# A change to a kernel

A Trainium2 kernel in Tile. Each change is traced through the code before it is run; then its result is given, and at the end why.

## The inputs

From the reference program:

~~~python
D_MODEL = 1024
BATCH = 1
SEQ = 512
DEPTH = 2
HEAD_DIM = 64
BLK = 128
GRID_W = 64
WIN_HEADS = 4
WIN_KV_HEADS = 2
WINDOW = 128
MLA_HEADS = 4
MLA_Q_RANK = 256
MLA_KV_RANK = 128
MLA_NOPE = 64
MLA_ROPE = 32
MLA_V = 64
AX_HEADS = 4
AX_KV_HEADS = 2
DIFF_HEADS = 4
DIFF_QK = 32
DIFF_V = 64
A_COLS = (WIN_HEADS + 2 * WIN_KV_HEADS) * HEAD_DIM
B_COLS = MLA_Q_RANK + MLA_KV_RANK + MLA_ROPE
C_COLS = (AX_HEADS + 2 * AX_KV_HEADS) * HEAD_DIM
D_COLS = DIFF_HEADS * (4 * DIFF_QK + DIFF_V)
N_IN = A_COLS + B_COLS + C_COLS + D_COLS
D_MIX = WIN_HEADS * HEAD_DIM + MLA_HEADS * MLA_V + AX_HEADS * HEAD_DIM + DIFF_HEADS * DIFF_V
D_FF = 2816
ROPE_BASE = 10000.0
NORM_EPS = 1e-5
NEG_INF = -1e30
kernel_name = "hybrid_parallel_heads_deepnorm_encoder"
_drawn_inputs = setup_inputs
def setup_inputs(seed: int = 0) -> dict:
    key = jax.random.key(seed)
    ks = jax.random.split(key, 20)
    f32 = jnp.float32
    beta = (8 * DEPTH) ** -0.25
    def nrm(k, shape, scale):
        return jax.random.normal(k, shape, f32) * scale
    return {
        "x": nrm(ks[0], (BATCH, SEQ, D_MODEL), 1.0),
        "w_in": nrm(ks[1], (DEPTH, D_MODEL, N_IN), D_MODEL ** -0.5),
        "win_sink": nrm(ks[2], (DEPTH, WIN_HEADS), 0.5),
        "mla_q_norm": 1.0 + nrm(ks[3], (DEPTH, MLA_Q_RANK), 0.02),
        "mla_w_uq": nrm(ks[4], (DEPTH, MLA_Q_RANK, MLA_HEADS * (MLA_NOPE + MLA_ROPE)), MLA_Q_RANK ** -0.5),
        "mla_kv_norm": 1.0 + nrm(ks[5], (DEPTH, MLA_KV_RANK), 0.02),
        "mla_w_ukv": nrm(ks[6], (DEPTH, MLA_KV_RANK, MLA_HEADS * (MLA_NOPE + MLA_V)), MLA_KV_RANK ** -0.5),
        "ax_q_norm": 1.0 + nrm(ks[7], (DEPTH, HEAD_DIM), 0.02),
        "ax_k_norm": 1.0 + nrm(ks[8], (DEPTH, HEAD_DIM), 0.02),
        "diff_lambda": nrm(ks[9], (DEPTH, 4, DIFF_QK), 0.1),
        "diff_subln": 1.0 + nrm(ks[10], (DEPTH, DIFF_V), 0.02),
        "w_out": nrm(ks[11], (DEPTH, D_MIX, D_MODEL), beta * D_MIX ** -0.5),
        "ffn_w_gu": nrm(ks[12], (DEPTH, 2, D_MODEL, 2 * D_FF), D_MODEL ** -0.5),
        "ffn_w_down": nrm(ks[13], (DEPTH, 2, D_FF, D_MODEL), beta * D_FF ** -0.5),
        "ln_g": 1.0 + nrm(ks[14], (DEPTH, 3, D_MODEL), 0.02),
        "ln_b": nrm(ks[15], (DEPTH, 3, D_MODEL), 0.02),
    }
def setup_inputs(seed=0):
    import zlib
    import numpy as np
    out = dict(_drawn_inputs(seed))
    spreads = {}
    factors = {'win_sink': 8.0,
     'mla_q_norm': 8.0,
     'mla_kv_norm': 8.0,
     'ax_q_norm': 8.0,
     'ax_k_norm': 8.0,
     'diff_lambda': 4.214,
     'diff_subln': 8.0}
    for name, (base, spread) in spreads.items():
        noise = np.random.default_rng([zlib.crc32(name.encode()), seed]).standard_normal(out[name].shape)
        drawn = base * np.exp(spread * noise) if base else spread * noise
        out[name] = __import__('jax').numpy.asarray(drawn.astype(out[name].dtype))
    for name, factor in factors.items():
        out[name] = (out[name] * factor).astype(out[name].dtype)
    return out
~~~

## The kernel

This version passes the check below. Parts that the changes do not touch are left out, as marked.

~~~python
import collections
import math
from contextlib import ExitStack
import numpy as np
import concourse.bass as bass
import concourse.tile as tile
from concourse import mybir
from concourse._compat import with_exitstack
F32 = mybir.dt.float32
F32R = mybir.dt.float32r
AF = mybir.ActivationFunctionType
ALU = mybir.AluOpType
AX = mybir.AxisListType
PSUM = bass.MemoryType.PSUM
P = 128
DM = 1024
S = 512
NT = S // P
DEPTH = 2
FF = 2816
NC = FF // P
KD = DM // P
ALPHA = (2 * DEPTH) ** 0.25
EPS = 1e-5
A0, B0, C0, D0 = 0, 512, 928, 1440
INV_A = 1.0 / ALPHA
FD = DM // 2
ROPE_SCALE = 96 ** -0.5
def shape_constants():
# ... lines 30 to 35 left out
    inv = (10000.0 ** (-np.arange(0, 32, 2, dtype=np.float64).astype(f).astype(np.float64) / 32)).astype(f)
    def cs(pos):
        ang = pos.astype(f)[:, None] * inv[None, :]
        ang = ang.astype(f).astype(np.float64)
        return np.cos(ang).astype(f), np.sin(ang).astype(f)
# ... lines 41 to 48 left out
    nat = lambda t: np.ascontiguousarray(t.reshape(NT, P, -1).transpose(1, 0, 2).reshape(P, -1)).astype(f)
    qs = f(ROPE_SCALE)
    cos_bt = np.ascontiguousarray(np.tile((cos_b * qs).T, (4, 1))).astype(f)
    sin_bt = np.ascontiguousarray(np.tile((sin_b * qs).T, (4, 1))).astype(f)
# ... lines 53 to 62 left out
def tile_encoder(ctx: ExitStack, tc: tile.TileContext, d: dict, out: bass.AP):
    nc = tc.nc
    ve, se, ge, te = nc.vector, nc.scalar, nc.gpsimd, nc.tensor
    def pool(name, bufs=1, **kw):
        return ctx.enter_context(tc.tile_pool(name=name, bufs=bufs, **kw))
    cst, st, raw, whi, wlo, blk, sm = (pool("cst"), pool("state"), pool("raw"), pool("whi"), pool("wlo"),
                                       pool("blk"), pool("small"))
    ps = pool("ps", 2, space=PSUM)
    RAW, WB = 3, 4
    BUFS = {"v": 8, "st": 8, "kr": 1, "hl": 10, "nat": 4, "tb": 3, "o": 2, "od": 1, "o2": 2, "p": 6, "oT": 8}
    NPT = 4
    LAG = 3
    BUDGET = {"C": 2.4, "D": 2.95, "A": 2.95, "B": 1.4, None: 2.95}
    HURRY = 30
    NA = 3
    def load(dst, src):
        nc.sync.dma_start(dst, src)
    def block(tag, name, dt=F32, width=512):
        return blk.tile([P, width], dt, tag=tag, name=name, bufs=BUFS[tag])
    BANKS = {"s": 2, "pt": 2, "pj": 3, "pv": 1}
    def bank(tag, name):
        return ps.tile([P, 512], F32, tag=tag, name=name, bufs=BANKS[tag])
    def bank4(tag, name):
        return bank(tag, name).rearrange("p (t c) -> p t c", c=P)
    pe = [0.0]
    def tr(o, a):
        te.transpose(o, a, ident)
        pe[0] += P / 2400.0
    const = {}
    for n in ("ident", "nd_d", "nd_a", "scales"):
        t = cst.tile(list(d[n].shape), F32, name=n)
        const[n] = t
    load(const["ident"], d["ident"])
    ident = const["ident"]
    mhalf = cst.tile([P, 24], F32, name="mhalf")
    ve.memset(mhalf, -0.5)
    x = [st.tile([P, DM], F32, name=f"x{t}") for t in range(NT)]
    xT = {}
    def new_xT():
        for hl in "hl":
            for g in range(2):
                xT[hl, g] = st.tile([P, 4, 512], F32R, tag="xT", name=f"xT{hl}{g}", bufs=4)
    def xk(hl, k, sl=slice(0, 512)):
        return xT[hl, k // 4][:, k % 4, sl]
    def to_xT(t):
        for g in range(2):
            b = bank4("pt", "xtp")
            for k in range(4):
                tr(b[:, k], x[t][:, (4 * g + k) * P:(4 * g + k + 1) * P])
            h = xT["h", g][:, :, t * P:(t + 1) * P]
            se.copy(h, b)
            ve.tensor_tensor(xT["l", g][:, :, t * P:(t + 1) * P], b, h.bitcast(F32), op=ALU.subtract)
    def wsplit(r, n, view, lo=None, pieces=1):
        h = whi.tile([P, DM], F32R, tag="h", name="wh", bufs=WB)
        l = wlo.tile([P, DM], F32R, tag="l", name="wl", bufs=WB)
        return split_into(h, l, r, n, view, lo, pieces)
    def split_into(h, l, r, n, view, lo, pieces):
        for i in range(pieces):
            q = slice(i * n // pieces, (i + 1) * n // pieces)
            if 2 * i % pieces == 0:
                w = slice(q.start, q.start + n // min(2, pieces))
                se.copy(h[:, w], r[:, w])
            (lo or ve).tensor_tensor(l[:, q], r[:, q], h[:, q].bitcast(F32), op=ALU.subtract)
        return view(h), view(l)
    def unit_rows(src, lo=None):
        r = raw.tile([P, DM], F32, tag="r", name="wr", bufs=RAW)
        load(r, src)
        return wsplit(r, DM, lambda a: a, lo)
    def unit_cols(srcs, lo=None, pieces=1, early=False):
        r = raw.tile([P, DM], F32, tag="r", name="wr", bufs=RAW)
        k = srcs[0].shape[1]
        n = sum(s.shape[2] for s in srcs)
        v = lambda a: a[:, :k * n].rearrange("p (k n) -> p k n", k=k)
        c = 0
        for s in srcs:
            load(v(r)[:, :, c:c + s.shape[2]], s)
            c += s.shape[2]
        if early:
            h, l = (blk.tile([P, DM], F32R, tag="pt", name="we", bufs=NPT) for _ in range(2))
            return split_into(h, l, r, k * n, v, lo, pieces)
        return wsplit(r, k * n, v, lo, pieces)
    def cols_of(w):
        return w.rearrange("(k p) f -> p k f", p=P)
    def mm(o, a, b, start, stop, **kw):
        te.matmul(o, a, b, start=start, stop=stop, **kw)
        n = 1
        for w in b.shape[1:]:
            n *= w
        pe[0] += n / 2400.0
    def proj_t(b, wh, wl, tok=slice(0, S)):
        b = b[:, tok]
        for k in range(KD):
            mm(b, wh[:, k], xk("h", k, tok), k == 0, False)
            mm(b, wh[:, k], xk("l", k, tok), False, False)
        for k in range(KD):
            mm(b, wl[:, k], xk("h", k, tok), False, k == KD - 1)
    def evac_high(b, h, scale=None):
        if scale is None:
            se.copy(h, b)
        else:
            se.activation(h, b, AF.Identity, scale=scale)
    def evac_low(b, h, l, scale=None):
        if scale is None:
            ve.tensor_tensor(l, b, h.bitcast(F32), op=ALU.subtract)
        else:
            ve.scalar_tensor_tensor(l, b, scale, h.bitcast(F32), op0=ALU.mult, op1=ALU.subtract)
    def evac(b, h, l, scale=None):
        evac_high(b, h, scale)
        evac_low(b, h, l, scale)
    def gain_tiles(l, i):
        out_ = []
        for n in range(2):
            for w in ("ln_g", "ln_b"):
                t = block("hl", w)
                load(t, d[w][l, i, n * FD:(n + 1) * FD].partition_broadcast(P))
                out_.append(t)
        return out_
    def layer_norm(t, accs, c, gb, shared=False):
        stt = sm.tile([P, 2, 6], F32, tag="bn", name="bn", bufs=2)
        xs = [x[t][:, n * FD:(n + 1) * FD] for n in range(2)]
        for n in range(2):
            ve.scalar_tensor_tensor(xs[n], accs[n], c * INV_A, xs[n], op0=ALU.mult, op1=ALU.add)
        for n in range(2):
            ve.bn_stats(stt[:, n], xs[n])
        mv = sm.tile([P, 2], F32, tag="mv", name="mv", bufs=2)
        ve.bn_aggr(mv, stt)
        rs = sm.tile([P, 2], F32, tag="rs", name="rs", bufs=2)
        ge.tensor_scalar(rs[:, 0:1], mv[:, 1:2], 1.0, EPS * INV_A * INV_A, op0=ALU.mult, op1=ALU.add)
        ge.tensor_tensor(rs[:, 1:2], rs[:, 0:1], mhalf[:, 0:1], op=ALU.pow)
        both = range(1 if shared else 2)
        for n in both:
            ve.scalar_tensor_tensor(xs[n], xs[n], mv[:, 0:1], gb[2 * n], op0=ALU.subtract, op1=ALU.mult)
        if shared:
            ge.tensor_scalar(rs[:, 0:1], mv[:, 0:1], rs[:, 1:2], -1.0, op0=ALU.mult, op1=ALU.mult)
            se.activation(xs[1], xs[1], AF.Identity, bias=rs[:, 0:1], scale=rs[:, 1:2])
            ge.tensor_tensor(xs[1], xs[1], gb[2], op=ALU.mult)
            ge.tensor_tensor(xs[1], xs[1], gb[3], op=ALU.add)
        for n in both:
            ve.scalar_tensor_tensor(xs[n], xs[n], rs[:, 1:2], gb[2 * n + 1], op0=ALU.mult, op1=ALU.add)
    TAIL = 4
    FSLOTS = ([("v", 1)] * 8 + [("st", 1)] * 8 + [("nat", 1)] * 4 + [("tb", 1)] * 2 + [("p", 1)] * 4 + [("pt", 2)] * NPT
              + [("hl", 1)] * 5 + [("oT", 1)] * 8)
    def h_tiles():
        q = list(FSLOTS)
        while q:
            tag, n = q.pop(0)
            if n == 2:
                t = blk.tile([P, 2, 512], F32R, tag="pt", name="hp", bufs=NPT)
                yield t[:, 0], t[:, 1]
            else:
                yield block(tag, "hh", F32R), block(q.pop(0)[0], "hl", F32R)
    def ffn(l, f, last):
        wgu = cols_of(d["ffn_w_gu"][l, f])
        wd = d["ffn_w_down"][l, f]
        H = []
        homes = h_tiles()
        def gu_unit(c, gu, lo=None, pieces=1, early=False):
            return unit_cols([wgu[:, :, gu * FF + c * P:gu * FF + (c + 1) * P]], lo, pieces, early)
        def hidden(c, gate, up):
            s = block("o", "silu")
            se.activation(s, gate, AF.Silu)
            ve.tensor_tensor(s, s, up, op=ALU.mult)
            hh, hl = next(homes)
            se.copy(hh, s)
            ge.tensor_tensor(hl, s, hh.bitcast(F32), op=ALU.subtract)
            H.append((hh, hl))
        first = [(c, gu) for gu in range(2) for c in range(2)]
        banks = {cg: bank(("pj", "s")[cg[1]], "gu") for cg in first}
        toks = slice(0, 256), slice(256, 512)
        units = {}
        def open_units(cgs):
            for cg in cgs:
                units[cg] = gu_unit(*cg, *((ge, 4) if cg[0] else (ve, 2)), cg[1] == 0)
        def open_proj(tok, cgs):
            for cg in cgs:
                proj_t(banks[cg], *units[cg], tok)
        if opening:
            opening.pop(0)()
            open_units(first[:2])
            open_proj(toks[0], first[:1])
            opening.pop(0)()
            open_units(first[2:])
            open_proj(toks[0], first[1:2])
            open_proj(toks[1], first[:2])
            for tok in toks:
                open_proj(tok, first[2:])
        else:
            open_units(first)
            for tok in toks:
                open_proj(tok, first)
        gb = gain_tiles(l, 2 * f)
        if opening:
            opening.pop(0)()
        for c in range(2):
            hidden(c, banks[c, 0], banks[c, 1])
        for c in range(2, NC):
            bs = []
            for gu in range(2):
                w = gu_unit(c, gu)
                bs.append(bank(("pj", "s")[gu], "gu"))
                proj_t(bs[gu], *w)
            hidden(c, *bs)
        acc = [[bank(tag, f"acc{t}{n}") for n, tag in enumerate(two)]
               for t, two in enumerate((("pt", "pt"), ("pv", "pj"), ("pj", "pj"), ("s", "s")))]
        def down(t, c, w, ns=range(2)):
            wh, wl = w
            hh, hl = H[c]
            tt = slice(t * P, (t + 1) * P)
            for n in ns:
                sl = slice(n * FD, (n + 1) * FD)
                mm(acc[t][n], hh[:, tt], wh[:, sl], c == 0, False)
                mm(acc[t][n], hl[:, tt], wh[:, sl], False, False)
                mm(acc[t][n], hh[:, tt], wl[:, sl], False, c == NC - 1)
        for c in range(NC - TAIL):
            w = unit_rows(wd[c * P:(c + 1) * P])
            for t in range(NT):
                down(t, c, w)
        ws = [unit_rows(wd[c * P:(c + 1) * P]) for c in range(NC - TAIL, NC)]
        if not last:
            new_xT()
        for t in range(NT):
            for n in range(2):
                for i in range(TAIL):
                    down(t, NC - TAIL + i, ws[i], (n,))
            layer_norm(t, acc[t], 0.5, gb, last and t == NT - 2)
            if last:
                for n in range(2 if t == NT - 1 else 1):
                    sl = slice(n * FD, (n + 1) * FD) if t == NT - 1 else slice(0, DM)
                    load(out[0, t * P:(t + 1) * P, sl], x[t][:, sl])
            else:
                to_xT(t)
    def shifted(dst, src):
        load(dst.bitcast(F32), src.bitcast(F32))
    def v_tiles(tag="v"):
        return [block(tag, f"v{kb}", F32R).rearrange("p (h c) -> p h c", c=P) for kb in range(NT)]
    def v_evac(vt, src, n, dup=1, lo=None):
        s3 = src.rearrange("p (h c) -> p h c", c=64)
        for par in range(2):
            dst = vt[:, par::2]
            sv = s3[:, par::2] if dup == 1 else s3
            hs = dst[:, :, 64 * par:64 * par + 64]
            ve.tensor_copy(hs, sv)
            (lo or ge).tensor_tensor(dst[:, :, 64 - 64 * par:128 - 64 * par], sv, hs.bitcast(F32), op=ALU.subtract)
    def settle(tag, o, width):
        c = block(tag, "nat", F32, width)
        se.copy(c, o[:, :width])
        return c
    def stat():
        return sm.tile([P, 4], F32, tag="l4", name="l4", bufs=14)
    def keys_of(i, band):
        return (max(0, i - 1), min(NT, i + 2)) if band else (0, NT)
    def rms_pow(dst, ss, n, k):
        ge.tensor_scalar(dst, ss, 1.0 / n, EPS, op0=ALU.mult, op1=ALU.add)
        ge.tensor_tensor(dst, dst, mhalf[:, :k], op=ALU.pow)
    def up(o, wh, wl, src):
        n = len(src)
        for k in range(n):
            mm(o, wh(k), src[k][0], k == 0, False)
            mm(o, wh(k), src[k][1], False, False)
        for k in range(n):
            mm(o, wl(k), src[k][0], False, k == n - 1)
    class Head:
        def __init__(self, gn, j, par, scores, v_of, slope=None, band=False, sink=None):
            self.gn, self.j, self.par, self.scores, self.v_of = gn, j, par, scores, v_of
            self.slope, self.band, self.sink = slope, band, sink
    class Block:
        def __init__(self, head, i):
            self.h, self.i = head, i
            self.k0, self.k1 = keys_of(i, head.band)
            self.n = (self.k1 - self.k0) * P
    def scores_of(b):
        b.sb = []
        for score in b.h.scores:
            sb = bank("s", "sc")[:, :b.n]
            score(sb, b.i, slice(b.k0 * P, b.k1 * P))
            b.sb.append(sb)
# ... lines 339 to 353 left out
    def exp_of(b):
        h = b.h
        for w, (sb, p) in enumerate(zip(b.sb, b.p)):
            src, sign = (sb, 1.0) if h.slope is None else (p, -1.0)
            se.activation(p, src, AF.Exp, bias=b.m[:, w:w + 1], scale=sign, accum_out=b.l[:, w:w + 1])
        if h.sink:
            se.activation(b.l[:, 2:3], b.m[:, 0:1], AF.Exp, bias=h.sink[1], scale=1.0)
    def factors_of(b):
        h, l = b.h, b.l
        if h.sink:
            ve.tensor_tensor(l[:, 0:1], l[:, 0:1], l[:, 2:3], op=ALU.add)
        if len(b.p) == 1:
            ve.reciprocal(l[:, 3:4], l[:, 0:1])
            ge.tensor_scalar(b.p[0], b.p[0], l[:, 3:4], 1.0, op0=ALU.mult, op1=ALU.mult)
        else:
            ve.reciprocal(l[:, 2:3], l[:, 1:2])
            ve.reciprocal(h.r8[:, b.i, h.par:h.par + 1], l[:, 0:1])
            ge.tensor_scalar(l[:, 3:4], l[:, 2:3], l[:, 0:1], h.nlam, op0=ALU.mult, op1=ALU.mult)
    def combine(b):
        ge.tensor_scalar(b.p[1], b.p[1], b.l[:, 3:4], 1.0, op0=ALU.mult, op1=ALU.mult)
        ge.tensor_tensor(b.p[0], b.p[0], b.p[1], op=ALU.add)
    def turn(b):
        h = b.h
        if b.i % 2 == 0:
            h.pts = [blk.tile([P, NT, 256], F32R, tag="pt", name=f"pt{hl}", bufs=NPT) for hl in "hl"]
        b.pts = h.pts
        b.tb = bank4("pt", "ptb")
        for kb in range(b.k0, b.k1):
            tr(b.tb[:, kb], b.p[0][:, (kb - b.k0) * P:(kb - b.k0 + 1) * P])
    def turned_high(b):
        e = b.i % 2
        b.ph, b.pl = (t[:, b.k0:b.k1, e * P:(e + 1) * P] for t in b.pts)
        se.copy(b.ph, b.tb[:, b.k0:b.k1])
    def turned_low(b):
        ve.tensor_tensor(b.pl, b.tb[:, b.k0:b.k1], b.ph.bitcast(F32), op=ALU.subtract)
    def values(b):
# ... lines 390 to 398 left out
        for part in range(2):
            for kb, q in work:
                mm(h.pv[:, 256 * j + q.start:256 * j + q.stop], h.v_of(kb), b.pts[part][:, kb, q], j == 0 and n == 0,
                   n == 2 * len(work) - 1, skip_group_check=True)
                n += 1
    def join(h, o2):
        main = slice(64 * h.par, 64 * h.par + 64)
        small = slice(64 - 64 * h.par, 128 - 64 * h.par)
        se.copy(o2[main], h.pv[small])
        ve.tensor_tensor(o2[main], o2[main], h.pv[main], op=ALU.add)
    def mixer(l):
        win = cols_of(d["w_in"][l])
        negsink = sm.tile([P, 4], F32, tag="sink", name="sink", bufs=1)
        nsink = sm.tile([P, 4], F32, tag="nsink", name="nsink", bufs=1)
# ... lines 413 to 420 left out
        le = sm.tile([P, 4], F32, tag="le", name="le", bufs=1)
# ... lines 422 to 427 left out
        gd = sm.tile([P, 2], F32, tag="gd", name="gd", bufs=1)
        for hh in range(2):
# ... lines 430 to 456 left out
        EARLY = 4
        raws, parts_of, state = {}, {}, {"load": 0, "split": 0, "free": 0}
        ON_POOL = (5, 6, 7)
        NOW = 9
        side = collections.deque()
        def lo_of(i):
            return ve if i not in ON_POOL else ge
        def sorted_parts(u, h, lo, views, src):
            for a, b_ in views:
                def f(a=a, b_=b_):
                    se.copy(a(h), b_(src))
                    ge.tensor_tensor(a(lo), b_(src), a(h).bitcast(F32), op=ALU.subtract)
                side.append((u, f))
        def split_early(i, r):
            hs, ls = [], []
            for which, keep in ((0, hs), (1, ls)):
                if i < 2:
                    t = blk.tile([P, 2, 512], F32R, tag="pt", name="we", bufs=NPT)
# ... lines 475 to 482 left out
        def split_later(u, r, n, view):
            h = whi.tile([P, DM], F32R, tag="h", name="wh", bufs=WB)
            lo = wlo.tile([P, DM], F32R, tag="l", name="wl", bufs=WB)
            eng, w = (ve, 512) if state["split"] - 1 not in ON_POOL else (ge, 256)
            for c0 in range(0, n, w):
                def f(c0=c0):
                    if c0 % 512 == 0:
                        q = slice(c0, min(c0 + 512, n))
                        se.copy(h[:, q], r[:, q])
                    q = slice(c0, min(c0 + w, n))
                    eng.tensor_tensor(lo[:, q], r[:, q], h[:, q].bitcast(F32), op=ALU.subtract)
                side.append((u, f))
            return view(h), view(lo)
        def side_step(n):
            for _ in range(min(n, len(side))):
                side.popleft()[1]()
        def parts(u):
            while any(v == u for v, _ in side):
                side.popleft()[1]()
            return parts_of[u]
        def unit_load():
# ... lines 504 to 506 left out
            r = raw.tile([P, DM], F32, tag="r", name="wr", bufs=RAW)
# ... lines 508 to 524 left out
        def unit_split():
# ... lines 526 to 528 left out
            if u_spec[u][0] == "uq":
                h, lo = (pl.tile([P, DM], F32R, tag=tg, name="wq", bufs=WB).rearrange("p (k n) -> p k n", k=2)
# ... lines 531 to 537 left out
            elif u_spec[u][0] == "ukv":
                h, lo = (pl.tile([P, DM], F32R, tag=tg, name="wk", bufs=WB) for pl, tg in ((whi, "h"), (wlo, "l")))
# ... lines 540 to 551 left out
        def unit_free(n=1):
            state["free"] += n
            fill_units()
        def fill_units():
            while state["split"] < min(len(order), max(state["free"], EARLY) + WB):
                while state["load"] < min(len(order), state["split"] + RAW):
                    unit_load()
                unit_split()
            while state["load"] < min(len(order), state["split"] + RAW):
                unit_load()
        later, out_banks = collections.deque(), [0]
        second = collections.deque()
        def flush_second():
            while second:
                second.popleft()()
        def take(item=None):
            _, nb, f1, f2 = item or later.popleft()
            if f1:
                f1()
            if f2 or nb:
                second.append(lambda: (f2 and f2(), out_banks.__setitem__(0, out_banks[0] - nb)))
        def flush():
            while later or second:
                while later:
                    take()
                flush_second()
        def defer(f1, f2=None, banks=1):
            later.append((now[0], banks, f1, f2))
        def pj(name):
            while out_banks[0] >= BANKS["pj"]:
                if not second:
                    take()
                flush_second()
            out_banks[0] += 1
            return bank("pj", name)
        now = [-1]
        def g_natural(name, width, done, n=2, more=0):
            us = [u for u in order if u[0] == name]
            for t0 in range(0, NT, n):
# ... lines 591 to 606 left out
                for e in range(n):
                    done(t0 + e, bs[e], int(e >= more))
        def g_part(u, scale, to):
            wh, wl = parts(u)
            o = pj("pjt")
            seq = [(wh, k, hl) for k in range(KD) for hl in "hl"] + [(wl, k, "h") for k in range(KD)]
            for n, (w, k, hl) in enumerate(seq):
                mm(o, w[:, k], xk(hl, k), n == 0, n == len(seq) - 1)
                if n % 2:
                    yield
            unit_free()
            defer_parts(o, scale, lambda v: to.__setitem__(u, v))
        def defer_parts(o, scale, give, tag="hl", banks=1):
            v = []
            def high():
                v.extend(block(tag, "ph", F32R) for _ in range(2))
                evac_high(o, v[0], scale)
            def low():
                evac_low(o, *v, scale)
                give(tuple(v))
            defer(high, low, banks)
        def g_turned(tiles, js, name, gains, to, more=0):
            yield "sync"
            for j in js:
                o = bank("pt", name) if j < more else pj(name)
                for t in range(NT):
                    tr(o[:, t * P:(t + 1) * P], tiles[t][:, j * P:(j + 1) * P])
                yield
                defer_parts(o, gains and gains[:, j:j + 1], to.append, banks=int(j >= more))
        def cost(b):
            return {"C": 2, "D": 2, "A": 2, "B": 3}[b.h.gn] * b.n / 2400.0
        def run(gen):
            for y in gen:
                if y == "sync":
                    flush()
            flush()
        oT, part = {}, {}
        def oT_tiles(gn, j):
            oT[gn, j] = tuple(block("oT", f"oT{gn}{j}{hl}", F32R) for hl in "hl")
            return oT[gn, j]
        def g_out(gns, done=None, ts=range(NT)):
            ks = [(gn, j) for gn in gns for j in range(2)]
            us = [("o" + gn, j) for gn in gns for j in range(2)]
            for t in ts:
                tt = slice(t * P, (t + 1) * P)
                accs = []
                for n in range(2):
                    acc = pj("op")
                    accs.append(acc)
                    sl = slice(n * FD, (n + 1) * FD)
                    for i, (kk, u) in enumerate(zip(ks, us)):
                        wh, wl = parts(u)
                        oh, ol = oT[kk]
                        mm(acc, oh[:, tt], wh[:, sl], i == 0, False)
                        mm(acc, ol[:, tt], wh[:, sl], False, False)
                        mm(acc, oh[:, tt], wl[:, sl], False, i == len(ks) - 1)
                        yield
                    if done is None:
                        defer(None, lambda t=t, sl=sl, acc=acc: add_out(x[t][:, sl], acc))
                if done is not None:
                    defer(None, lambda t=t, accs=accs: done(t, accs), 2)
        def add_out(xs, acc):
            ve.scalar_tensor_tensor(xs, acc, INV_A, xs, op0=ALU.mult, op1=ALU.add)
        def stack_d(h):
            (qh, ql), (kh, kl) = part["Dq", h // 2], part["Dk", h // 2]
            for m in range(2):
                r = slice(64 * (h % 2) + 32 * m, 64 * (h % 2) + 32 * m + 32)
                qs, ks = block("st", "dq", F32R), block("st", "dk", F32R)
                for e, (a, bb) in enumerate(((qh, kh), (ql, kh), (qh, kl))):
                    shifted(qs[32 * e:32 * e + 32], a[r])
                    shifted(ks[32 * e:32 * e + 32], bb[r])
                stack["D", h, m] = qs, ks
# ... lines 679 to 696 left out
        def score64(key, e, extra=None):
            def f(sb, i, ks):
                qss, k1, k2 = stack[key]
                q = qss[e][:, i * P:(i + 1) * P]
                mm(sb, q, k1[:, ks], True, False)
                mm(sb, q, k2[:, ks], False, extra is None)
                if extra is not None:
                    mm(sb, stack[extra][:96, i * P:(i + 1) * P], kr[:96, ks], False, True)
            return f
        def score_d(h, m):
            def f(sb, i, ks):
                qs, k1 = stack["D", h, m]
                mm(sb, qs[:96, i * P:(i + 1) * P], k1[:96, ks], True, True)
            return f
# ... lines 711 to 715 left out
        gqk = sm.tile([P, 2, 2, 64], F32, tag="gqk", name="gqk", bufs=1)
# ... lines 717 to 722 left out
        cg = block("tb", "cgq")
# ... lines 724 to 733 left out
        ssc = sm.tile([P, NT, 6], F32, tag="ssc", name="ssc", bufs=1)
        def c_done(t, o, nb):
            defer(lambda: c_post(t, o), None, nb)
# ... lines 737 to 750 left out
                    def part(a, w):
                        return a.rearrange("p (h a w c) -> p h a w c", h=6, a=2, w=2)[:, h0:h1, :, w]
# ... lines 753 to 761 left out
        ktab = sm.tile([P, 2, NT, 32], F32, tag="ktab", name="ktab", bufs=1)
# ... lines 763 to 765 left out
        krn = sm.tile([P, NT, 32], F32, tag="krn", name="krn", bufs=1)
        def x_done(t, o, nb):
            defer(lambda: x_post(t, o), None, nb)
        def x_post(t, o):
            o = settle("p", o, 288)
            v_evac(vd[t], o[:, 32:288], 4)
            ge.tensor_tensor(krn[:, t], o[:, 0:32], ktab[:, 0, t], op=ALU.mult)
            tm = sm.tile([P, 32], F32, tag="ktm", name="ktm", bufs=2)
            for hh in range(2):
                ge.tensor_tensor(tm[:, 16 * hh:16 * hh + 16], o[:, 16 - 16 * hh:32 - 16 * hh],
                                 ktab[:, 1, t, 16 * hh:16 * hh + 16], op=ALU.mult)
            ge.tensor_tensor(krn[:, t], krn[:, t], tm, op=ALU.add)
# ... lines 778 to 796 left out
        kr = block("kr", "kr", F32R)
        for e, a in enumerate((0, 0, 1)):
            shifted(kr[32 * e:32 * e + 32], krp[a])
        gb = sm.tile([P, 3], F32, tag="gb", name="gb", bufs=1)
# ... lines 801 to 805 left out
        ssb = sm.tile([P, NT, 2], F32, tag="ssb", name="ssb", bufs=1)
# ... lines 807 to 809 left out
            def squares():
                c_ = c[0]
                sq = block("o", "bsq", F32, 384)
                se.activation(sq[:, 0:256], c_[:, 128:384], AF.Square, accum_out=ssb[:, t, 0:1])
                se.activation(sq[:, 256:384], c_[:, 384:512], AF.Square, accum_out=ssb[:, t, 1:2])
                ge.tensor_scalar(ssb[:, t, 0:1], ssb[:, t, 0:1], 0.5, 0.0, op0=ALU.mult, op1=ALU.add)
                rms_pow(ssb[:, t], ssb[:, t], 128, 2)
            def scaled():
                c_ = c[0]
                yv.append(c_[:, 0:128])
                ge.tensor_scalar(c_[:, 128:384], c_[:, 128:384], ssb[:, t, 0:1], 1.0, op0=ALU.mult, op1=ALU.mult)
                ge.tensor_scalar(c_[:, 384:512], c_[:, 384:512], ssb[:, t, 1:2], 1.0, op0=ALU.mult, op1=ALU.mult)
                cn.append(c_[:, 128:512])
            defer(squares, None, 0)
            defer(lambda: None, scaled, 0)
        def v_a(t):
            va.append(block("v", "va", F32R).rearrange("p (h c) -> p h c", c=P))
            v_evac(va[t], yv[t], 2, dup=2, lo=ve)
        bp = {}
        def v_b(src):
            v = block("v", "vb", F32R).rearrange("p (h c) -> p h c", c=P)
            v_evac(v, src, 4)
            vb.append(v)
        def g_up_common():
# ... lines 834 to 853 left out
            defer_parts(cosb, None, lambda v: bp.__setitem__("qr", v), banks=0)
        def g_one(o, wh, wl, src):
            up(o, lambda k: wh[k], lambda k: wl[k], src)
            yield
# ... lines 858 to 864 left out
            def high():
                vq.extend(block("nat", "qn", F32R) for _ in range(2))
                se.activation(vq[0], oq, AF.Copy, scale=ROPE_SCALE)
            def low():
                ve.scalar_tensor_tensor(vq[1], oq, ROPE_SCALE, vq[0].bitcast(F32), op0=ALU.mult, op1=ALU.subtract)
                bp["q", j] = vq
# ... lines 871 to 874 left out
        def stack_b(h):
            stack64(("B", h), bp["q", h // 2], (h % 2,), bp["k", h // 2], h % 2)
            qq = block("st", "qq", F32R)
            for ee, a in enumerate((0, 1, 0)):
                shifted(qq[32 * ee:32 * ee + 32], bp["qr"][a][32 * h:32 * h + 32])
            stack["Br", h] = qq
        passed = set()
        def mark(name):
            defer(lambda: None, lambda: passed.add(name), 0)
# ... lines 884 to 919 left out
        held = [None]
# ... lines 921 to 933 left out
        def reach(tick, name):
            while name not in passed:
                y = held[0] if held[0] is not None else next(fill)
                held[0] = None
                flush()
                if isinstance(y, int) and tick < y:
                    held[0] = y
                    assert name in passed, (name, tick, y)
# ... lines 942 to 958 left out
        def at(tick, f):
            events.setdefault(tick, []).append(f)
        def after(mark, f):
            def g(tick):
                reach(tick, mark)
                f()
            return g
# ... lines 966 to 974 left out
        def close(h, tick):
# ... lines 976 to 986 left out
                def settle_pair(_):
                    h_, l_ = oT_tiles(*key)
                    se.copy(h_, o2)
                    second.append(lambda: ve.tensor_tensor(l_, o2, h_.bitcast(F32), op=ALU.subtract))
                at(tick + 1, settle_pair)
                return
            on, sq, ssd = [], [], []
            def first(_):
                b1 = bank4("pt", "rt1")
                for t in range(NT):
                    tr(b1[:, t], o2[:, t * P:(t + 1) * P])
                on.append(block("od", "don"))
                on.append(on[0].rearrange("p (h c) -> p h c", c=64))
                se.copy(on[0].rearrange("p (t c) -> p t c", c=P), b1)
            def squares(_):
                sq.append(block("o", "dsq"))
                se.activation(sq[0], on[0], AF.Square)
                ssd.extend(sm.tile([P, 8], F32, tag="ssd", name="ssd", bufs=4) for _ in range(2))
                r8 = h.r8.rearrange("p t h -> p (t h)")
                def means():
                    ve.tensor_reduce(ssd[0], sq[0].rearrange("p (h c) -> p h c", c=64), AX.X, ALU.add)
                    ve.tensor_tensor(ssd[1], r8, r8, op=ALU.mult)
                    ve.tensor_tensor(ssd[0], ssd[0], ssd[1], op=ALU.mult)
                    rms_pow(ssd[0], ssd[0], 64, 8)
                second.append(means)
            def scaled(_):
                ve.tensor_tensor(ssd[0], ssd[0], h.r8.rearrange("p t h -> p (t h)"), op=ALU.mult)
                ve.tensor_tensor(on[1], on[1], ssd[0].unsqueeze(2).to_broadcast([P, 8, 64]), op=ALU.mult)
            def last(_):
                b2 = bank("pt", "rt2")
                for t in range(NT):
                    tr(b2[:, t * P:(t + 1) * P], on[0][:, t * P:(t + 1) * P])
                h_, l_ = oT_tiles(*key)
                evac_high(b2, h_, gd[:, 1:2])
                second.append(lambda: evac_low(b2, h_, l_, gd[:, 1:2]))
# ... lines 1022 to 1025 left out
        for h in heads:
            if h.gn == "D":
                if h.par == 0:
                    r8s[h.j] = sm.tile([P, NT, 2], F32, tag="r8", name="r8", bufs=2)
                h.r8, h.nlam = r8s[h.j], nlam
        N = len(blocks)
# ... lines 1032 to 1034 left out
        for n in range(N + LAG + 5):
# ... lines 1036 to 1050 left out
            flush_second()
            if b0:
                with tc.high_priority(HURRY):
                    max_of(b0)
            if two:
                with tc.high_priority(HURRY):
                    exp_of(b0)
            if b2:
                turned_high(b2)
            if b3 and b3.i == 3:
                close(b3.h, n)
            for item in items:
                if item[2]:
                    take(item)
            for f in events.pop(n, []):
                f(n)
            if two:
                factors_of(b0)
                combine(b0)
            elif b0:
                with tc.high_priority(HURRY):
                    exp_of(b0)
            if b2:
                turned_low(b2)
            flush_second()
            side_step(1)
            target = max(target + BUDGET[b0.h.gn if b0 else None], pe[0])
            advance(n, target - (cost(bn) if bn else 0.0))
            target = min(target, pe[0] + 3.0)
            if bn:
                scores_of(bn)
        assert not events
        now[0] = 10 ** 6
        run(fill)
        assert len(passed) == 6
        lngb = gain_tiles(l, 1)
        new_xT()
        def finish(t, accs):
            layer_norm(t, accs, 1.0, lngb)
            to_xT(t)
        for gns, ts in (("B", range(NA)), ("AB", range(NA, NT))):
            for y in g_out(gns, finish, ts):
                flush()
        flush()
    def enter(ts):
        for t in ts:
            load(x[t], d["x"][0, t * P:(t + 1) * P])
        for t in ts:
            to_xT(t)
    def constants():
        for n in ("nd_d", "nd_a", "scales"):
            load(const[n], d[n])
    new_xT()
    opening = [lambda: enter((0, 1)), lambda: enter((2, 3)), constants]
    for l in range(DEPTH):
        ffn(l, 0, False)
        mixer(l)
        ffn(l, 1, l == DEPTH - 1)
_INS = ["x", "w_in", "win_sink", "mla_q_norm", "mla_w_uq", "mla_kv_norm", "mla_w_ukv", "ax_q_norm", "ax_k_norm",
        "diff_lambda", "diff_subln", "w_out", "ffn_w_gu", "ffn_w_down", "ln_g", "ln_b"]
def kernel(**inputs):
    import concourse.bacc as _bacc
    from concourse.bass_utils import run_bass_kernel_spmd as _run
    nc = _bacc.Bacc("TRN2", target_bir_lowering=False, num_devices=1, dynamic_dma_scratch_size=256)
    arrays, args = {}, {}
    given = {n: np.ascontiguousarray(inputs[n]) for n in _INS}
    given.update(shape_constants())
    for n, a in given.items():
        arrays[f"in_{n}_dram"] = a
        args[n] = nc.dram_tensor(f"in_{n}_dram", a.shape, mybir.dt.from_np(a.dtype), kind="ExternalInput").ap()
    out = nc.dram_tensor("out_0_dram", (1, S, DM), F32, kind="ExternalOutput").ap()
    with tile.TileContext(nc) as tc:
        tile_encoder(tc, args, out)
    r = _run(nc, [arrays], core_ids=[0])
    return r.results[0]["out_0_dram"]
~~~

## The check

Each version is built for the chip and then run in the instruction-level simulator with its race detector on. The run must end, and the outputs must be finite and agree with the reference within bounds. A version can fail by a data race, a semaphore race, a deadlock, NaN or inf, wrong values, a read of memory that it has not written, or a refusal by the build. The simulator fills memory that was never written with NaN and refuses most reads of bytes that still belong to an earlier tile. Tile gives a tile its slot at its first write; tiles of one tag take their slots in the order in which the code first writes them, while other ready work may be reordered; a deadlock over slots is found when the kernel is built.

## Change 1, to the kernel above

~~~diff
--- before.py
+++ after.py
@@ -104,14 +104,70 @@
                 xT[hl, g] = st.tile([P, 4, 512], F32R, tag="xT", name=f"xT{hl}{g}", bufs=4)
     def xk(hl, k, sl=slice(0, 512)):
         return xT[hl, k // 4][:, k % 4, sl]
-    def to_xT(t):
+    def turned_x(t):
+        bs = []
         for g in range(2):
             b = bank4("pt", "xtp")
             for k in range(4):
                 tr(b[:, k], x[t][:, (4 * g + k) * P:(4 * g + k + 1) * P])
+            bs.append(b)
+            yield g, b
+    def to_xT(t):
+        for g, b in turned_x(t):
             h = xT["h", g][:, :, t * P:(t + 1) * P]
             se.copy(h, b)
             ve.tensor_tensor(xT["l", g][:, :, t * P:(t + 1) * P], b, h.bitcast(F32), op=ALU.subtract)
+    al = {}
+    kept = {}
+    def new_al():
+        kept.clear()
+        for n in (4, 5, 6, 7):
+            t = st.tile([P, 8, 256], F32R, tag="xT", name=f"al{n}", bufs=4)
+            al[n] = [(t[:, 0:4], t[:, 4:8], 0, 4)]
+        for n, tag in ((1, "st"), (2, "st"), (3, "v")):
+            al[n] = []
+            for k0 in (0, 2):
+                h, l = (block(tag, f"al{n}", F32R).rearrange("p (k c) -> p k c", k=2) for _ in range(2))
+                al[n].append((h, l, k0, 2))
+    def alk(n, hl, k):
+        for h, l, k0, nk in al[n]:
+            if k0 <= k < k0 + nk:
+                return (h if hl == "h" else l)[:, k - k0]
+    def al_split(n, i, src, sign=1.0):
+        for h, l, k0, nk in al[n]:
+            cs = slice(i * P, (i + 1) * P)
+            v = src[:, k0:k0 + nk]
+            if sign == 1.0:
+                se.copy(h[:, :, cs], v)
+                ve.tensor_tensor(l[:, :, cs], v, h[:, :, cs].bitcast(F32), op=ALU.subtract)
+            else:
+                se.activation(h[:, :, cs], v, AF.Copy, scale=sign)
+                ve.scalar_tensor_tensor(l[:, :, cs], v, sign, h[:, :, cs].bitcast(F32), op0=ALU.mult, op1=ALU.subtract)
+    def b4(tag, name):
+        return block(tag, name).rearrange("p (t c) -> p t c", c=P)
+    def to_al(t):
+        i = t % 2
+        if t < 2:
+            for g, b in turned_x(t):
+                kept[g, i] = b4("hl", "ac")
+                se.copy(kept[g, i], b)
+                al_split(1 + g, i, b, -1.0)
+            return
+        (_, b0), (_, b1) = list(turned_x(t))
+        a22 = b4("tb", "a22")
+        se.copy(a22, b1)
+        al_split(4, i, b1, -1.0)
+        t5, t7 = b4("tb", "t5"), b4("tb", "t7")
+        ve.tensor_tensor(t5, b0, a22, op=ALU.subtract)
+        ve.tensor_tensor(t7, b0, kept[0, i], op=ALU.subtract)
+        al_split(5, i, t5)
+        t6 = kept[0, i]
+        ve.tensor_tensor(t6, t6, t5, op=ALU.subtract)
+        al_split(7, i, t7)
+        al_split(6, i, t6)
+        t3 = kept[1, i]
+        ve.tensor_tensor(t3, t3, t6, op=ALU.subtract)
+        al_split(3, i, t3)
     def wsplit(r, n, view, lo=None, pieces=1):
         h = whi.tile([P, DM], F32R, tag="h", name="wh", bufs=WB)
         l = wlo.tile([P, DM], F32R, tag="l", name="wl", bufs=WB)
@@ -200,86 +256,162 @@
         for n in both:
             ve.scalar_tensor_tensor(xs[n], xs[n], rs[:, 1:2], gb[2 * n + 1], op0=ALU.mult, op1=ALU.add)
     TAIL = 4
-    FSLOTS = ([("v", 1)] * 8 + [("st", 1)] * 8 + [("nat", 1)] * 4 + [("tb", 1)] * 2 + [("p", 1)] * 4 + [("pt", 2)] * NPT
-              + [("hl", 1)] * 5 + [("oT", 1)] * 8)
-    def h_tiles():
-        q = list(FSLOTS)
-        while q:
-            tag, n = q.pop(0)
-            if n == 2:
-                t = blk.tile([P, 2, 512], F32R, tag="pt", name="hp", bufs=NPT)
-                yield t[:, 0], t[:, 1]
-            else:
-                yield block(tag, "hh", F32R), block(q.pop(0)[0], "hl", F32R)
-    def ffn(l, f, last):
+    NB = NC // 2
+    HSLOTS = (["v"] * 4 + ["nat"] * 4 + ["tb"] * 3 + ["hl"] * 6 + ["p"] * 5)
+    TMP = ["o", "o", "od", "o2", "o2", "kr"]
+    def ffn(l, f, last, to_next):
         wgu = cols_of(d["ffn_w_gu"][l, f])
         wd = d["ffn_w_down"][l, f]
+        ring = {"raw": 0, "tmp": 0}
+        slots = list(HSLOTS)
         H = []
-        homes = h_tiles()
-        def gu_unit(c, gu, lo=None, pieces=1, early=False):
-            return unit_cols([wgu[:, :, gu * FF + c * P:gu * FF + (c + 1) * P]], lo, pieces, early)
-        def hidden(c, gate, up):
-            s = block("o", "silu")
-            se.activation(s, gate, AF.Silu)
-            ve.tensor_tensor(s, s, up, op=ALU.mult)
-            hh, hl = next(homes)
-            se.copy(hh, s)
-            ge.tensor_tensor(hl, s, hh.bitcast(F32), op=ALU.subtract)
-            H.append((hh, hl))
-        first = [(c, gu) for gu in range(2) for c in range(2)]
-        banks = {cg: bank(("pj", "s")[cg[1]], "gu") for cg in first}
-        toks = slice(0, 256), slice(256, 512)
-        units = {}
-        def open_units(cgs):
-            for cg in cgs:
-                units[cg] = gu_unit(*cg, *((ge, 4) if cg[0] else (ve, 2)), cg[1] == 0)
-        def open_proj(tok, cgs):
-            for cg in cgs:
-                proj_t(banks[cg], *units[cg], tok)
+        def raw_tile(name):
+            ring["raw"] += 1
+            if ring["raw"] % 7 in (1, 3, 5):
+                return raw.tile([P, DM], F32, tag="r", name=name, bufs=RAW)
+            return blk.tile([P, DM], F32, tag="pt", name=name, bufs=NPT)
+        def tmp(name):
+            ring["tmp"] += 1
+            return block(TMP[ring["tmp"] % len(TMP)], name)
+        def parts4(r, early=None):
+            if early is None:
+                h = whi.tile([P, DM], F32R, tag="h", name="wh", bufs=WB)
+                lo = wlo.tile([P, DM], F32R, tag="l", name="wl", bufs=WB)
+                pieces = [(h, lo, 0, 4)]
+            else:
+                pieces = [(block(early, "we", F32R), block(early, "we", F32R), k0, 2) for k0 in (0, 2)]
+            out_ = []
+            for h, lo, k0, nk in pieces:
+                q = slice(k0 * 256, (k0 + nk) * 256)
+                se.copy(h, r[:, q])
+                ve.tensor_tensor(lo, r[:, q], h.bitcast(F32), op=ALU.subtract)
+                out_.append(tuple(w.rearrange("p (k c) -> p k c", c=256) for w in (h, lo)) + (k0, nk))
+            return out_
+        def product(n, o, w, first):
+            for c in range(2):
+                seq = []
+                for h, lo, k0, nk in w:
+                    for k in range(nk):
+                        seq += [(h, k, k0 + k, "h"), (h, k, k0 + k, "l")]
+                for h, lo, k0, nk in w:
+                    for k in range(nk):
+                        seq.append((lo, k, k0 + k, "h"))
+                for m, (a, k, kk, hl) in enumerate(seq):
+                    mm(o[:, c], a[:, k, c * P:(c + 1) * P], alk(n, hl, kk), first and c == 0 and m == 0,
+                       c == 1 and m == len(seq) - 1, skip_group_check=True)
+        class Pair:
+            def __init__(self, j):
+                self.j, self.w = j, {}
+            def load(self):
+                j = self.j
+                self.r = {}
+                for n, k, u in ((11, 0, 0), (21, 1, 0), (12, 0, 1), (22, 1, 1)):
+                    self.r[n] = raw_tile(f"b{n}")
+                    load(self.r[n].rearrange("p (k c) -> p k c", k=4),
+                         wgu[:, 4 * k:4 * k + 4, u * FF + j * 256:u * FF + (j + 1) * 256])
+                return self
+            def prep12(self, early=(None, None)):
+                self.w[1] = parts4(self.r[11], early[0])
+                self.w[2] = parts4(self.r[21], early[1])
+                return self
+            def prep_rest(self):
+                r = self.r
+                add = lambda o, a, b: ve.tensor_tensor(o, a, b, op=ALU.add)
+                add(r[11], r[11], r[12])
+                t2 = raw_tile("t2")
+                add(t2, r[11], r[22])
+                self.w[6] = parts4(t2)
+                self.w[5] = parts4(r[11])
+                add(r[12], r[12], r[22])
+                self.w[7] = parts4(r[12])
+                self.w[3] = parts4(r[22])
+                add(r[21], r[21], t2)
+                self.w[4] = parts4(r[21])
+                return self
+            def bank(self, tag, name):
+                return bank(tag, name).rearrange("p (c t) -> p c t", c=2)
+            def run12(self):
+                self.a = self.bank("s", "ga")
+                product(1, self.a, self.w[1], True)
+                self.s1 = tmp("s1").rearrange("p (c t) -> p c t", c=2)
+                se.copy(self.s1, self.a)
+                b = self.bank("pj", "gb")
+                product(2, b, self.w[2], True)
+                ve.tensor_tensor(self.s1, b, self.s1, op=ALU.add)
+            def run_rest(self):
+                v3 = lambda t: t.rearrange("p (c t) -> p c t", c=2)
+                a = self.a
+                product(6, a, self.w[6], False)
+                u2 = v3(tmp("u2"))
+                se.copy(u2, a)
+                c = self.bank("pj", "gc")
+                product(5, c, self.w[5], True)
+                p5 = v3(tmp("p5"))
+                se.copy(p5, c)
+                product(7, a, self.w[7], False)
+                ve.tensor_tensor(p5, a, p5, op=ALU.add)
+                product(3, c, self.w[3], False)
+                se.activation(self.s1, self.s1, AF.Silu, scale=-1.0)
+                ve.tensor_tensor(u2, c, u2, op=ALU.add)
+                product(4, a, self.w[4], False)
+                h0 = v3(block(slots.pop(0), "h0"))
+                ve.tensor_tensor(h0, self.s1, u2, op=ALU.mult)
+                s2 = v3(tmp("s2"))
+                se.activation(s2, a, AF.Silu, scale=-1.0)
+                h1 = v3(block(slots.pop(0), "h1"))
+                ve.tensor_tensor(h1, s2, p5, op=ALU.mult)
+                H.append((h0, h1))
+        p0, p1 = Pair(0), Pair(1)
         if opening:
             opening.pop(0)()
-            open_units(first[:2])
-            open_proj(toks[0], first[:1])
+            p0.load().prep12(("p", "nat"))
+            p0.run12()
             opening.pop(0)()
-            open_units(first[2:])
-            open_proj(toks[0], first[1:2])
-            open_proj(toks[1], first[:2])
-            for tok in toks:
-                open_proj(tok, first[2:])
         else:
-            open_units(first)
-            for tok in toks:
-                open_proj(tok, first)
+            p0.load().prep12(("p", "nat"))
+            p0.run12()
+        p1.load().prep12()
+        p1.run12()
         gb = gain_tiles(l, 2 * f)
         if opening:
             opening.pop(0)()
-        for c in range(2):
-            hidden(c, banks[c, 0], banks[c, 1])
-        for c in range(2, NC):
-            bs = []
-            for gu in range(2):
-                w = gu_unit(c, gu)
-                bs.append(bank(("pj", "s")[gu], "gu"))
-                proj_t(bs[gu], *w)
-            hidden(c, *bs)
+        p0.prep_rest()
+        p0.run_rest()
+        p1.prep_rest()
+        p1.run_rest()
+        for j in range(2, NB):
+            p = Pair(j).load().prep12().prep_rest()
+            p.run12()
+            p.run_rest()
         acc = [[bank(tag, f"acc{t}{n}") for n, tag in enumerate(two)]
                for t, two in enumerate((("pt", "pt"), ("pv", "pj"), ("pj", "pj"), ("s", "s")))]
+        hparts = {}
+        def h_of(c, t):
+            j = c // 2
+            if j not in hparts:
+                tag = ("v", "p")[j % 2] if c < NC - TAIL else "oT"
+                hparts[j] = []
+                for src in H[j]:
+                    hh, hl = (block(tag, n, F32R).rearrange("p (c t) -> p c t", c=2) for n in ("hh", "hl"))
+                    se.copy(hh, src)
+                    ve.tensor_tensor(hl, src, hh.bitcast(F32), op=ALU.subtract)
+                    hparts[j].append((hh, hl))
+            return tuple(w[:, c % 2, (t % 2) * P:(t % 2 + 1) * P] for w in hparts[j][t // 2])
         def down(t, c, w, ns=range(2)):
             wh, wl = w
-            hh, hl = H[c]
-            tt = slice(t * P, (t + 1) * P)
+            hh, hl = h_of(c, t)
             for n in ns:
                 sl = slice(n * FD, (n + 1) * FD)
-                mm(acc[t][n], hh[:, tt], wh[:, sl], c == 0, False)
-                mm(acc[t][n], hl[:, tt], wh[:, sl], False, False)
-                mm(acc[t][n], hh[:, tt], wl[:, sl], False, c == NC - 1)
+                mm(acc[t][n], hh, wh[:, sl], c == 0, False)
+                mm(acc[t][n], hl, wh[:, sl], False, False)
+                mm(acc[t][n], hh, wl[:, sl], False, c == NC - 1)
         for c in range(NC - TAIL):
             w = unit_rows(wd[c * P:(c + 1) * P])
             for t in range(NT):
                 down(t, c, w)
         ws = [unit_rows(wd[c * P:(c + 1) * P]) for c in range(NC - TAIL, NC)]
-        if not last:
-            new_xT()
+        if to_next:
+            to_next[0]()
         for t in range(NT):
             for n in range(2):
                 for i in range(TAIL):
@@ -290,7 +422,7 @@
                     sl = slice(n * FD, (n + 1) * FD) if t == NT - 1 else slice(0, DM)
                     load(out[0, t * P:(t + 1) * P, sl], x[t][:, sl])
             else:
-                to_xT(t)
+                to_next[1](t)
     def shifted(dst, src):
         load(dst.bitcast(F32), src.bitcast(F32))
     def v_tiles(tag="v"):
@@ -1084,10 +1216,10 @@
         run(fill)
         assert len(passed) == 6
         lngb = gain_tiles(l, 1)
-        new_xT()
+        new_al()
         def finish(t, accs):
             layer_norm(t, accs, 1.0, lngb)
-            to_xT(t)
+            to_al(t)
         for gns, ts in (("B", range(NA)), ("AB", range(NA, NT))):
             for y in g_out(gns, finish, ts):
                 flush()
@@ -1096,16 +1228,16 @@
         for t in ts:
             load(x[t], d["x"][0, t * P:(t + 1) * P])
         for t in ts:
-            to_xT(t)
+            to_al(t)
     def constants():
         for n in ("nd_d", "nd_a", "scales"):
             load(const[n], d[n])
-    new_xT()
+    new_al()
     opening = [lambda: enter((0, 1)), lambda: enter((2, 3)), constants]
     for l in range(DEPTH):
-        ffn(l, 0, False)
+        ffn(l, 0, False, (new_xT, to_xT))
         mixer(l)
-        ffn(l, 1, l == DEPTH - 1)
+        ffn(l, 1, l == DEPTH - 1, (new_al, to_al) if l < DEPTH - 1 else None)
 _INS = ["x", "w_in", "win_sink", "mla_q_norm", "mla_w_uq", "mla_kv_norm", "mla_w_ukv", "ax_q_norm", "ax_k_norm",
         "diff_lambda", "diff_subln", "w_out", "ffn_w_gu", "ffn_w_down", "ln_g", "ln_b"]
 def kernel(**inputs):
~~~

### Trace

1. The hunks in diff order.
 - `turned_x`, `to_xT`: the transposes become a generator over `ps` tag "pt" (2 banks).
 - `new_al`, `al_split`, `to_al`: activation operands 1 to 7 in tags "xT" (4), "st" (8) and "v" (4); copies in "hl" (4) and "tb" (3 per t).
 - `ffn`: `h_tiles` and `hidden` go. In come `raw_tile` (tag "r" of `raw`, tag "pt" of `blk`), `tmp`, `parts4` (whi "h", wlo "l", or early "p"/"nat"), `product`, `Pair`, and `h_of` (tags "v", "p", "oT").
 - Tail, mixer end and driver: `to_next` selects `(new_xT, to_xT)` or `(new_al, to_al)`.

2. Is the seven-product algebra right? Let Aij be (token half, k half) and Bij (k half, gate/up).
 - Left operands: al1 = -A11, al2 = -A12, al4 = -A22, al5 = A21-A22, al7 = A21-A11, al6 = A11-A21+A22, al3 = A12-al6.
 - Right operands: w1 = B11, w2 = B21, w5 = B11+B12, w6 = w5+B22, w7 = B12+B22, w3 = B22, w4 = B21+w6.
 - `s1` = -(A11B11+A12B21), and `AF.Silu, scale=-1.0` restores the sign.
 - u2 + c = al1w1 + al6w6 + al5w5 + al3w3. The B11 terms are -A11 + (A11-A21+A22) + (A21-A22) = 0. The B12 terms are al6+al5 = A11. The B22 terms are al6+al3 = A12. This is the first half's up projection.
 - p5 = al1w1 + al6w6 + al7w7 + al5w5. B11 gives 0, B12 gives A11+al7 = A21, and B22 gives al6+al7 = A22. Correct.
 - a at the end: B11 gives -A11+al6-A22 = -A21, B21 gives -A22, B12 gives al6+al7-A22 = 0, and B22 the same. The silu sign is right. Values hold.

3. Does one start flag per bank serve both column halves? `first and c == 0 and m == 0` clears the bank's written-bits. By the Trainium skill's page "PSUM — Partial Sum Buffer" the zero region is the whole 2 KiB bank over the written quadrants, so the c = 1 columns find clear bits and overwrite. Products 6, 7, 4 (bank a) and 3 (bank c) come with `first` False and add to set bits. The c = 0 and c = 1 columns are disjoint, so no partial sum is lost.

4. Shapes and names. `alk` gives [128, 256], stationary slices are [128, 128], and `o[:, c]` is [128, 256]. `self.r[n]` seen as [128, 4, 256] matches the `wgu` slice, and 11 pairs of 256 columns make 2816. Inside the methods `load` and `bank` resolve to the enclosing functions, because class names are not in a method's scope. al1 and al2 are complete after tokens 0 and 1, before `p0.run12()`. Vector operands pair at most one PSUM input with an SBUF one, and no Pool operand lies in PSUM. Nothing is refused here.

5. Can `h_of` get its "p" slots? HSLOTS holds v 4, nat 4, tb 3, hl 6, p 5: 22 tiles for 11 pairs. Pairs 8, 9 and 10 hold 1, 2 and 2 of the six "p" slots, so one is free when `hparts[1]` needs four. Pairs 9 and 10 split into "oT", which holds 8, and those splits need only H. As ready work they may go ahead and free four "p" slots, after which five are free. This is a reliance on reordering, but not by itself a cycle.

6. Does `raw_tile` have room when both opening pairs are loaded? The rule is `ring["raw"] % 7 in (1, 3, 5)` for tag "r" (RAW = 3), otherwise "pt" (NPT = 4). The calls in order:
 - p0 loads: 1 r11 → "r"; 2 r21 → "pt"; 3 r12 → "r"; 4 r22 → "pt".
 - p1 loads: 5 r11 → "r"; 6 r21 → "pt"; 7 r12 → "pt" (7 % 7 = 0); 8 r22 → "r" (8 % 7 = 1).
 - p0 `t2 = raw_tile("t2")`: 9 % 7 = 2 → "pt".
 `p1.load().prep12()` stands before `p0.prep_rest()`, so tiles 1 to 8 come first. Eight raw tiles then compete for seven slots, and t2 is a ninth.

7. Which "pt" tile can leave for tile 9? Its first write is `add(t2, r[11], r[22])`. The four "pt" slots hold tiles 2, 4, 6 and 7.
 - Tile 2 (p0 r21) is last used in `add(r[21], r[21], t2)` and the split after it: it needs t2.
 - Tile 4 (p0 r22) is an input of t2's own write: it needs t2.
 - Tile 6 (p1 r21) is last used in p1's `add(r[21], r[21], t2)` and the split after it. That needs p1's t2, which is tile 10 on tag "r", and p1's r22, which is tile 8 on "r".
 - Tile 7 (p1 r12) is last used in p1's `add(r[12], r[12], r[22])` and its split: it needs tile 8.

8. Can tile 8 get an "r" slot without t2? Tag "r" holds tiles 1, 3 and 5.
 - Tile 1 (p0 r11) is read by the write of t2.
 - Tile 3 (p0 r12) is read by `self.w[7] = parts4(r[12])`, whose whi tile comes after that of `self.w[6] = parts4(t2)`. Tiles of tag "h" are first written in code order, so w7 follows w6 and needs t2.
 - Tile 5 (p1 r11) is read by p1's w5, whose "h" tile is later still in that order.
 So tile 8 waits for t2 as well.

9. Could reordering break the circle, as it does in step 5? The instructions free to run are p1's w1 and w2 splits, `run12` of both pairs, the gain loads and `add(r[11], r[11], r[12])` of both pairs. None of them is the last reader of tiles 1 to 7. The early "p"/"nat" pieces release w1 and w2 of p0, not the raw tiles, since `prep_rest` reads those again. Nor does an earlier user of "pt" matter: in the first `ffn` the tag starts empty and tiles 2, 4, 6 and 7 fill it. The wait is closed on every order.

10. Remaining places. A steady pair (j ≥ 2) uses five raw tiles in a seven-slot ring, so only the overlapped opening overflows. In the tail, `to_al` needs 4 "hl", 3 "tb" per t and 4 "v", all released by the `hparts` splits. `list(turned_x(t))` holds both "pt" banks, which exist.

11. Finding. Algebra, flags, shapes and operands hold. In the first feed-forward, p0's t2 needs a "pt" slot of `blk`, and each of the four holders can be released only after t2 is written. This cycle is certain on every schedule and is met when slots are allotted, before any simulation. The forecast is a deadlock found by the build.

Verdict before the run: it deadlocks (chance of passing: 5 in 100).

### Result

The version deadlocked.

~~~text
DeadlockException: Deadlock detected!
Tile t2_372 (needed by I-373, InstTensorTensor from kernel.py::319) is waiting for a slot of tag 'pt' of pool 'blk' (bufs=4); all of that tag's slots are held by b12_295, b21_154, b21_293, b22_158.
Tile b22_297 (needed by I-298, InstDMACopy from kernel.py::79) is waiting for a slot of tag 'r' of pool 'raw' (bufs=3); all of that tag's slots are held by b11_152, b11_291, b12_156.
Tile sink_13857 (needed by I-13859, InstDMACopy from kernel.py::79) is waiting for a slot of tag 'sink' (without tag= or offset=, a tile's tag is its name) of pool 'small' (bufs=1); all of that tag's slots are held by sink_3613.
Tile gd_13869 (needed by I-13870, InstDMACopy from kernel.py::79) is waiting for a slot of tag 'gd' (without tag= or offset=, a tile's tag is its name) of pool 'small' (bufs=1); all of that tag's slots are held by gd_3625.
Tile gqk_13945 (needed by I-13946, InstDMACopy from kernel.py::79) is waiting for a slot of tag 'gqk' (without tag= or offset=, a tile's tag is its name) of pool 'small' (bufs=1); all of that tag's slots are held by gqk_3701.
Tile ktab_14143 (needed by I-14144, InstDMACopy from kernel.py::79) is waiting for a slot of tag 'ktab' (without tag= or offset=, a tile's tag is its name) of pool 'small' (bufs=1); all of that tag's slots are held by ktab_3899.
Tile gb_14439 (needed by I-14440, InstDMACopy from kernel.py::79) is waiting for a slot of tag 'gb' (without tag= or offset=, a tile's tag is its name) of pool 'small' (bufs=1); all of that tag's slots are held by gb_4195.
If the tiles on a line above must be live at the same time, raise bufs= for their tag or give some of them another tag.
  line 1254, in kernel: with tile.TileContext(nc) as tc:
~~~

## Trying a fix

Steps 6 to 9 found this fault. `t2_372` is p0's ninth raw tile; the "pt" holders `b21_154`, `b22_158`, `b21_293` and `b12_295` are tiles 2, 4, 6 and 7, and `b22_297`, held out by `b11_152`, `b12_156` and `b11_291`, is tile 8 on "r".

~~~diff
--- before.py
+++ after.py
@@ -371,4 +371,5 @@
             p0.load().prep12(("p", "nat"))
             p0.run12()
+        p0.prep_rest()
         p1.load().prep12()
         p1.run12()
@@ -376,5 +377,4 @@
         if opening:
             opening.pop(0)()
-        p0.prep_rest()
         p0.run_rest()
         p1.prep_rest()
~~~

With `p0.prep_rest()` first, `t2` is raw tile 5 and takes the third "r" slot, so p0's raw tiles can all be released. The risk is tag "h": p0 needs five tiles before p1's two, and `gb` of p1 precedes `gc` of p0 in "pj". Products 6 and 7 of p0 still free two slots, p1's product 1 frees another. The "p" splits of step 5 also still rely on reordering. Chance of passing: 80 in 100.

The patched version passed the check.

The pass confirms the closed wait and shows that tag "h" and the reordering of step 5 hold in the build; the patched version was not run on a chip. The try's "p0's ninth raw tile" is wrong: `t2` was the ninth of both pairs, p0's fifth. The patch cures the fault, but p1's loads and splits take their slots behind all of p0's. A fifth "pt" slot, space permitting, is another place, untested.

## Why change 1 failed

The rule that decides the case is stated with the check: a tile takes its slot at its first write, and tiles of one tag are first written in code order. Before the change, each raw tile of the feed-forward, on tag "r" of `raw`, was read only by its own split into high and low parts. Its release never needed a further raw tile, so several units could be loaded ahead safely. `prep_rest` broke that property, because all four of a pair's own loads are held until a fifth tile, `t2`, is written: `r[11]`, `r[22]` and `r[21]` by their own readers, and `r[12]` by the order of tag "h".

On a chip. The build stops while the instructions are being ordered, so no program exists and nothing reaches a chip.

The trace in hindsight. The trace's forecast was right, and steps 6 to 8 decided it.

Step 9 is incomplete where it says "The instructions free to run are". p0's `add(r[12], r[12], r[22])` was ready too, and the message's `sink_3613` shows a mixer tile already placed. Neither frees a raw slot, so the conclusion stands.

Step 10 errs in "all released by the `hparts` splits". The splits of the even pairs 0 to 8 also take "v", four tiles each, and those are released by the `down` matmuls.

Step 5's reliance on reordering was not reached by the failing build. The patched version keeps those lines and passed, so the order that step 5 describes could be found.

To carry over. When a change overlaps the loads of two work items on a ring of tagged slots, number every allocation in code order, temporaries included, and ask for each holder whether its last reader needs the tile that is waiting, directly or through another tile that waits or the order of another tag.
